# A change to a kernel

A Trainium2 kernel in Tile. Each change is traced through the code before it is run; then its result is given, and at the end why.

## The inputs

From the reference program:

~~~python
D_MODEL = 1024
BATCH = 1
SEQ = 2048
DEPTH = 1
CHUNK = 64
N_MIXERS = 2
CONV_WIDTH = 3
N_HEADS = 16
HEAD_DIM = D_MODEL // N_HEADS
LEFT_CHUNKS = 8
BAND = (LEFT_CHUNKS + 1) * CHUNK
MAX_REL_DIST = 256
N_REL = 2 * MAX_REL_DIST + 1
D_FF = (((8 * D_MODEL + 2) // 3 + 255) // 256) * 256
N_CONV_LAYERS = (DEPTH + N_MIXERS - 1) // N_MIXERS
N_ATTN_LAYERS = DEPTH // N_MIXERS
N_ADA = 6
RMS_EPS = 1e-6
NEG_INF = -1e30
kernel_name = "hybrid_conv_chunkattn_sandwich_adaln"
_drawn_inputs = setup_inputs
def setup_inputs(seed: int = 0) -> dict:
    key = jax.random.key(seed)
    ks = jax.random.split(key, 14)
    f32 = jnp.float32
    sd = D_MODEL ** -0.5
    x = jax.random.normal(ks[0], (BATCH, SEQ, D_MODEL), f32)
    c = jax.random.normal(ks[1], (BATCH, D_MODEL), f32)
    ada_w = jax.random.normal(ks[2], (DEPTH, D_MODEL, N_ADA * D_MODEL), f32) * (0.5 * sd)
    ada_b = jax.random.normal(ks[3], (DEPTH, N_ADA * D_MODEL), f32) * 0.02
    norm_gains = 1.0 + 0.02 * jax.random.normal(ks[4], (DEPTH, 4, D_MODEL), f32)
    conv_w_in = jax.random.normal(ks[5], (N_CONV_LAYERS, D_MODEL, 3 * D_MODEL), f32) * sd
    conv_w = jax.random.normal(ks[6], (N_CONV_LAYERS, CONV_WIDTH, D_MODEL), f32) * (CONV_WIDTH ** -0.5)
    conv_w_out = jax.random.normal(ks[7], (N_CONV_LAYERS, D_MODEL, D_MODEL), f32) * sd
    attn_w_qkv = jax.random.normal(ks[8], (N_ATTN_LAYERS, D_MODEL, 3 * D_MODEL), f32) * sd
    attn_rel_bias = jax.random.normal(ks[9], (N_ATTN_LAYERS, N_HEADS, N_REL), f32) * 0.1
    attn_w_out = jax.random.normal(ks[10], (N_ATTN_LAYERS, D_MODEL, D_MODEL), f32) * sd
    ffn_w_gate_up = jax.random.normal(ks[11], (DEPTH, D_MODEL, 2 * D_FF), f32) * sd
    ffn_w_down = jax.random.normal(ks[12], (DEPTH, D_FF, D_MODEL), f32) * (D_FF ** -0.5)
    return {"x": x, "c": c, "ada_w": ada_w, "ada_b": ada_b, "norm_gains": norm_gains,
            "conv_w_in": conv_w_in, "conv_w": conv_w, "conv_w_out": conv_w_out,
            "attn_w_qkv": attn_w_qkv, "attn_rel_bias": attn_rel_bias, "attn_w_out": attn_w_out,
            "ffn_w_gate_up": ffn_w_gate_up, "ffn_w_down": ffn_w_down}
def setup_inputs(seed=0):
    import zlib
    import numpy as np
    out = dict(_drawn_inputs(seed))
    spreads = {}
    factors = {'norm_gains': 3.769}
    for name, (base, spread) in spreads.items():
        noise = np.random.default_rng([zlib.crc32(name.encode()), seed]).standard_normal(out[name].shape)
        drawn = base * np.exp(spread * noise) if base else spread * noise
        out[name] = __import__('jax').numpy.asarray(drawn.astype(out[name].dtype))
    for name, factor in factors.items():
        out[name] = (out[name] * factor).astype(out[name].dtype)
    return out
~~~

## The kernel

This version passes the check below. Parts that the changes do not touch are left out, as marked.

~~~python
from contextlib import ExitStack
from functools import partial
import numpy as np
import concourse.bass as bass
import concourse.tile as tile
from concourse import mybir
from concourse._compat import with_exitstack
F32 = mybir.dt.float32
F32R = mybir.dt.float32r
AF = mybir.ActivationFunctionType
ALU = mybir.AluOpType
P = 128
D = 1024
T = 2048
FF = 2816
KD = D // P
NF = FF // P
FH = NF // 2
EPS = 1e-6
CH = 512
NU = 2
SUBS = ((0, 4), (4, 4), (8, 3))
LEAD = 3
UNSPLIT = {"P5": "c"}
EARLY = 5
WHOLE, BLOCKS, SUMS, HIGH, LOW = 5, 9, 7, 5, 4
NBIG, NWP, NRAW, NTMP, NRB = 17, 7, 16, 10, 2
VB, VG, VW, VC = 0, 48, 80, 104
FEATURES = {"P1": "A11", "P2": "A12", "P3": "S4", "P4": "A22", "P5": "S1", "P6": "S2", "P7": "S3"}
LEAD_TURN = ("P1", "P2", "P7", "P6", "P5", "P3", "P4")
STEP_TURN = ("P1", "P2", "P6", "P5", "P3", "P7", "P4")
# ... lines 32 to 47 left out
):
    nc = tc.nc
    class Engine:
        def __init__(self, engine):
            self.engine = engine
        def __getattr__(self, op):
            f = getattr(self.engine, op)
            def emit(*args, **kwargs):
                return tc.keep_in_program_order(f(*args, **kwargs))
            return emit
    V, A, PE, G, SP = map(Engine, (nc.vector, nc.scalar, nc.tensor, nc.gpsimd, nc.sync))
    const = ctx.enter_context(tc.tile_pool(name="const", bufs=1))
    bigs, pairs, raws, sb = (ctx.enter_context(tc.tile_pool(name=n, bufs=1)) for n in ("bigs", "pairs", "raws", "sb"))
    dram = ctx.enter_context(tc.tile_pool(name="dram", bufs=1, space=bass.MemoryType.DRAM))
    ps = ctx.enter_context(tc.tile_pool(name="ps", bufs=1, space=bass.MemoryType.PSUM))
    def big(name, dt=F32):
        return bigs.tile([P, 4, CH], dt, tag="big", bufs=NBIG, name=name)
    def raw(name):
        return raws.tile([P, CH], F32, tag="raw", bufs=NRAW, name=name)
    def pair(name):
        return pairs.tile([P, 2, CH], F32, tag="wp", bufs=NWP, name=name)
    def tmp(name):
        return sb.tile([P, CH + 2], F32, tag="tmp", bufs=NTMP, name=name)
    def small(n, name):
        return sb.tile([P, n], F32, tag="small", bufs=16, name=name)
    def bank(name):
        return ps.tile([P, CH], F32, tag="mm", bufs=8, name=name)
    now = [0]
    waiting = []
    def later(slots, f):
        waiting.append((now[0] + slots, len(waiting), f))
    def run(gen):
        def step():
            n = next(gen, None)
            if n is not None:
                later(n, step)
        step()
    def due():
        while True:
            ready = [w for w in waiting if w[0] <= now[0]]
            if not ready:
                return
            for w in sorted(ready, key=lambda w: w[:2]):
                waiting.remove(w)
                w[2]()
    def spare_bank():
        s = slots[min(int(now[0]), len(slots) - 1)]
        return s.ph.kind in ("in", "gu") or s.op not in ("P1", "P2")
    vt = const.tile([P, 112 + 24], F32, name="vt")[:, :112]
    A.dma_start(vt, vec)
    ident = const.tile([P, P], F32, name="ident")
    c_half = [tmp(f"c1_{h}")[:, :CH] for h in range(2)]
    for h in range(2):
        A.dma_start(c_half[h], c_row[:, h * CH : (h + 1) * CH].to_broadcast((P, CH)))
    A.dma_start(ident, eye)
    one = const.tile([P, P], F32, name="one")
    V.memset(one, 1.0)
    mean = const.tile([P, 1], F32, name="mean")
    V.memset(mean, 1.0 / D)
    mhalf = const.tile([P, 4], F32, name="mhalf")
    V.memset(mhalf, -0.5)
    carry = const.tile([P, KD, 2], F32, name="carry")
    V.memset(carry, 0.0)
    cact = const.tile([P, KD], F32, name="cact")
    A.activation(cact, vt[:, VC : VC + KD], AF.Silu)
    V.tensor_scalar(vt[:, VG : VG + 4 * KD], vt[:, VG : VG + 4 * KD], -0.5, None, ALU.mult)
    mA = [const.tile([P, KD], F32, name=f"mA{i}") for i in range(2)]
    mB = [const.tile([P, KD], F32, name=f"mB{i}") for i in range(2)]
    mG = [const.tile([P, KD], F32, name=f"mG{i}") for i in range(2)]
    def col(t, k):
        return t[:, k : k + 1]
    def columns(row, r, n=4):
        A.copy(r[0:1, : n * P], row[0:1, : n * P])
        for c in range(n):
            PE.transpose(row[:, c : c + 1], r[0:1, c * P : (c + 1) * P], ident[0:1, 0:1])
    def mods_later(ms, pace):
        s2 = {(m, h): sb.tile([P, KD], F32, tag="ms", bufs=4, name=f"ms{m}_{h}") for m in ms for h in range(2)}
        for h in range(2):
            half = slice(h * CH, (h + 1) * CH)
            row = raw(f"c{ms[0]}_{h}")
            SP.dma_start(row, c_row[:, half].to_broadcast((P, CH)))
            todo = [(m, n) for m in ms for n in range(KD)]
            tiles = {}
            def load(i, half=half, todo=todo, tiles=tiles):
                if i < len(todo):
                    m, n = todo[i]
                    tiles[i] = raw(f"ada{m}_{half.start}_{n}")
                    SP.dma_start(tiles[i], ada[m - 1, n][:, half])
            load(0)
            yield pace
            load(1)
            yield pace
            A.activation(row, row, AF.Silu)
            load(2)
            yield pace
            for i, (m, n) in enumerate(todo):
                load(i + 3)
                t = tiles.pop(i)
                V.tensor_tensor_reduce(t, t, row, 1.0, 0.0, ALU.mult, ALU.add, col(s2[m, h], n))
                yield pace
        for m in ms:
            i, which = m // 3, m % 3
            t = small(KD, f"mf{m}")
            V.tensor_tensor(t, s2[m, 0], s2[m, 1], ALU.add)
            b = vt[:, VB + m * KD : VB + (m + 1) * KD]
            if which == 0:
                V.tensor_tensor(mB[i], t, b, ALU.add)
            else:
                V.tensor_tensor(t, t, b, ALU.add)
                g = VG + (2 * i + which - 1) * KD
                if which == 1:
                    V.scalar_tensor_tensor(mA[i], t, 1.0, vt[:, g : g + KD], ALU.add, ALU.mult)
                else:
                    V.tensor_tensor(mG[i], t, vt[:, g : g + KD], ALU.mult)
            yield 1
    def root(v, name):
        p, t = small(4, name + "p"), small(4, name + "t")
        G.tensor_tensor(p, v, mhalf, ALU.pow)
        yield 1
        q = sb.tile([P, 4], F32, tag="q", bufs=8, name=name + "q")
        V.tensor_tensor(t, p, p, ALU.mult)
        V.tensor_tensor(t, t, v, ALU.mult)
        V.scalar_tensor_tensor(q, t, -3.0, p, ALU.add, ALU.mult)
        return q
    def at_once(gen):
        while True:
            try:
                next(gen)
            except StopIteration as e:
                return e.value
    def diagonal(q, name):
        dg = tmp(name + "d")
        for t in range(4):
            V.tensor_scalar(dg[:, t * P : (t + 1) * P], ident, q[:, t : t + 1], None, ALU.mult)
        return dg
    def spread(dg, name):
        ps_ = bank(name + "b")
        PE.matmul(ps_, one, dg[:, :CH], start=True, stop=True)
        rb = sb.tile([P, CH], F32, tag="rb", bufs=NRB, name=name + "r")
        A.copy(rb, ps_)
        return rb
    def spread_later(q, name, put, lag=4):
        dg = diagonal(q, name)
        yield lag
        put(spread(dg, name))
    def norm_of_sums(acc, name):
        st = bank(name + "s")
        for t in range(4):
            PE.matmul(st[:, t : t + 1], acc[:, t * P : (t + 1) * P], mean, start=True, stop=True)
        v = small(4, name + "v")
        V.tensor_scalar(v, st[:, :4], EPS, None, ALU.add)
        yield 1
        return (yield from root(v, name))
    def norm_of_rows(g, name, put):
        s = [small(4, f"{name}a{i}") for i in range(2)]
        rows = [(t, i) for t in range(4) for i in range(2)]
        xr = {}
        def load(k):
            if k < len(rows):
                t, i = rows[k]
                xr[k] = raw(f"xr{g}{t}{i}")
                r0 = g * CH + t * P
                SP.dma_start(xr[k], x[r0 : r0 + P, i * CH : (i + 1) * CH])
        load(0)
        yield 2
        for k, (t, i) in enumerate(rows):
            load(k + 1)
            yield 2
            A.activation(xr[k], xr[k], AF.Square, scale=1.0 / 32.0, accum_out=s[i][:, t : t + 1])
        yield 1
        v = small(4, name + "v")
        V.tensor_tensor(v, s[0], s[1], ALU.add)
        V.tensor_scalar(v, v, EPS, None, ALU.add)
        yield 1
        q = yield from root(v, name)
        yield 1
        yield from spread_later(q, name, put, 6)
    def scratch(shape, name):
        return dram.tile(shape, F32, name=name)
    ops = ("A11", "A12", "A22", "S1", "S2", "S3", "S4")
    y_d = [{o: scratch([P, 4, CH], f"y{u}{o}") for o in ops} for u in range(NU)]
    act_d = [{o: scratch([P, FH, CH], f"act{u}{o}") for o in ops} for u in range(NU)]
    z_d = [[scratch([P, KD, CH], f"z{u}{c}") for c in range(2)] for u in range(NU)]
    x1_d = [[scratch([P, KD, CH], f"x1{u}{c}") for c in range(2)] for u in range(NU)]
    z2_d = [[scratch([P, KD, CH], f"z2{u}{c}") for c in range(2)] for u in range(NU)]
    weights = {"in": w_in, "out": w_out, "gu": w_gu, "down": w_down}
    kept = {}
    def width(kind, grp):
        return P * (SUBS[grp // 4][1] if kind == "down" else 4)
    def load_block(kind, grp, b):
        n = width(kind, grp)
        t = raw(f"{kind}{grp}b{b}")
        SP.dma_start(t[:, :n], weights[kind][grp, b][:, :n])
        return t[:, :n]
    class Blocks:
        NEEDS = {"P1": ("11",), "P2": ("21",), "P7": ("12", "22"), "P6": ("12", "22", "11+")}
        AFTER = {"P5": ("P2", "P6")}
        FROM = {"11": 0, "12": 1, "22": 2, "21": 3, "11+": 0}
        def __init__(self, kind, grp):
            self.kind, self.grp, self.b, self.split, self.summed = kind, grp, {}, {}, set()
        def load(self, op):
            for i in self.NEEDS.get(op, ()):
                if i not in self.b:
                    self.b[i] = load_block(self.kind, self.grp, self.FROM[i])
        def sum(self, op):
            b = self.b
            if op in ("P7", "P6") and "T3" not in self.summed:
                self.summed.add("T3")
                V.tensor_tensor(b["12"], b["22"], b["12"], ALU.subtract)
            if op == "P6":
                V.tensor_tensor(b["11+"], b["12"], b["11+"], ALU.add)
            if op == "P5":
                V.tensor_tensor(b["21"], b["21"], b["11+"], ALU.subtract)
                V.tensor_tensor(b["11+"], b["22"], b["11+"], ALU.subtract)
        def operand(self, op):
            return self.b[{"P1": "11", "P2": "21", "P3": "22", "P4": "21", "P5": "11+", "P6": "11+", "P7": "12"}[op]]
    class Between(Blocks):
        TURN = ("P1", "P3", "P5", "P2", "P7", "P6", "P4")
        NEEDS = {"P1": ("11",), "P3": ("22",), "P5": ("12",), "P2": ("21",)}
        AFTER = {"P5": ("P1",), "P6": ("P5",), "P4": ("P2",)}
# ... lines 268 to 277 left out
        def operand(self, op):
            return self.b[{"P1": "11", "P3": "22", "P5": "11", "P2": "21", "P7": "12", "P6": "11", "P4": "21"}[op]]
    class Single:
        AFTER = {}
        def __init__(self, kind, grp, cols):
            self.kind, self.grp, self.cols = kind, grp, cols
        def load(self, op):
            self.t = raw(f"{self.kind}{self.grp}{op}")[:, : self.cols.stop - self.cols.start]
            if op in ("P1", "P2", "P3"):
                src = weights[self.kind][self.grp, {"P1": 0, "P2": 3, "P3": 2}[op]]
            else:
                src = kept[self.kind, self.grp, op]
            SP.dma_start(self.t, src[:, self.cols])
        def sum(self, op):
            pass
        def operand(self, op):
            return self.t
    def sums_later(kind, grps, pace):
        for grp in grps:
            n = width(kind, grp)
            def done(op, t, grp=grp, n=n):
                kept[kind, grp, op] = scratch([P, CH], f"k{kind}{grp}{op}")
                later(3, lambda: A.dma_start(kept[kind, grp, op][:, :n], t))
            b11, b12 = (load_block(kind, grp, b) for b in (0, 1))
            yield pace
            b22 = load_block(kind, grp, 2)
            yield pace
            G.tensor_tensor(b11, b12, b11, ALU.subtract)
            done("P5", b11)
            b21 = load_block(kind, grp, 3)
            yield pace
            G.tensor_tensor(b12, b22, b12, ALU.subtract)
            done("P7", b12)
            yield pace
            G.tensor_tensor(b22, b22, b11, ALU.subtract)
            done("P6", b22)
            yield pace
            G.tensor_tensor(b21, b21, b22, ALU.subtract)
            done("P4", b21)
            yield pace
    class Weight:
        def __init__(self, kind, grp, op, of, keep=False, ks=None, whole_words=False):
            self.whole_words = whole_words
            self.kind, self.grp, self.op, self.of, self.keep = kind, grp, op, of, keep
# ... lines 322 to 328 left out
        def whole(self):
            if self.of is None:
                self.w = pair(f"{self.kind}{self.grp}{self.op}k")
                SP.dma_start(self.w[:, :, : self.n], kept[self.key][:, :, : self.n])
        def blocks(self):
            if self.of:
                self.of.load(self.op)
        def sums(self):
            if self.of:
                for op in self.of.AFTER.get(self.op, ()):
                    advance("low", self.of.split[op].place)
                self.of.sum(self.op)
        def high(self):
            if self.of:
                self.t = self.of.operand(self.op)
                if self.whole_words:
                    return
                self.w = pair(f"{self.kind}{self.grp}{self.op}")
                A.copy(self.w[:, 0, : self.n].bitcast(F32R), self.t)
        def low(self):
            if self.of and not self.whole_words:
                w, n = self.w, self.n
                V.tensor_tensor(w[:, 1, :n].bitcast(F32R), self.t, w[:, 0, :n], ALU.subtract)
                if self.keep:
                    kept[self.key] = scratch([P, 2, CH], f"k{self.kind}{self.grp}{self.op}")
                    E, lag = (SP, 1) if self.kind == "gu" else (A, 2)
                    later(lag, lambda: E.dma_start(kept[self.key][:, :, :n], w[:, :, :n]))
# ... lines 356 to 368 left out
        def __init__(self, ph, n, op, sub=0):
# ... lines 370 to 404 left out
    class Group:
        def __init__(self, ph, n, what, i):
            self.ph, self.n, self.what, self.i = ph, n, what, i
            self.name = f"{ph.name}{what}{i}"
            self.done = set()
# ... lines 410 to 420 left out
        def act(self, tok):
            k, pos = self.i % FH, 2 * (self.i // FH)
            if k not in self.ph.y:
                self.ph.y[k] = big(f"{self.ph.name}a{k}")
            return self.ph.y[k][:, pos + tok, :]
# ... lines 426 to 447 left out
        def ready(self, c):
            self.done.add(c)
            getattr(self, "ready_" + self.what)(c)
# ... lines 451 to 463 left out
        def ready_C(self, c):
            self.ready_c(c, 4)
        def taps(self, u, j, pos):
# ... lines 467 to 471 left out
            def rest():
                V.scalar_tensor_tensor(t, u[:, 1 : CH + 1], w(1), t, ALU.mult, ALU.add)
                V.scalar_tensor_tensor(t, u[:, 0:CH], w(0), t, ALU.mult, ALU.add)
            lag = 2.5 if self.n < LEAD else 1.5
            later(lag, lambda: A.activation(t, u[:, 2:], AF.Copy, scale=w(2)))
            later(lag + (0.5 if self.n < LEAD else 1), rest)
        def ready_b(self, c):
            if self.n < LEAD:
                later(3, partial(self.gated, c))
            else:
                self.gated(c)
        def gated(self, c):
# ... lines 484 to 491 left out
            for pos, src in both:
                V.tensor_tensor(t[:, pos, :], src, t[:, pos, :], ALU.mult)
            own = self.n == len(ph.groups) - 1 and stay[ph.u]
            if c == "12":
                for op, pos in ("A11", 0), ("A12", 2):
                    if own:
                        later(0.5, partial(own[op][0], t[:, pos, :]))
                        later(1, partial(own[op][1], t[:, pos, :]))
                    else:
                        later(1, partial(store_operands, y_d[ph.u], self.i, (op, t[:, pos, :])))
            self.done.add("gated" + c)
            if {"gated12", "gated21"} <= self.done:
                run(sums(t, y_d[ph.u], self.i, f"{self.name}s", own))
        def ready_g(self, c):
            if c in ("11", "21"):
                t = self.c11 if c == "11" else self.c21
                later(2 if c == "11" else 1.5, lambda: A.activation(t, t, AF.Silu))
            elif c == "12":
                V.tensor_tensor(self.act(0), self.pa, self.c11, ALU.mult)
            if c == "21":
                later(2.5, self.last_g)
        def last_g(self):
            ph, k = self.ph, self.i % FH
            V.tensor_tensor(self.act(1), self.c21, self.c22, ALU.mult)
            if self.i >= FH:
                later(1, partial(store_operands, act_d[ph.u], k, ("A11", ph.y[k][:, 0, :]), ("A12", ph.y[k][:, 2, :])))
                run(sums(ph.y[k], act_d[ph.u], k, f"{self.name}s"))
        def ready_z(self, c):
            ph = self.ph
            tok, n = {"11": (0, self.i), "12": (0, self.i + 4), "21": (1, self.i), "22": (1, self.i + 4)}[c]
            z = ph.z(tok, n)
            if c == "12":
                A.copy(z, self.pa)
            ph.tiles_done[tok] += 1
            scaled_z = partial(A.activation, z, z, AF.Copy, scale=col(mG[1], n))
            if ph.last and ph.tiles_done[1] == KD:
                ph.sq = tmp("lastq")
                A.activation(ph.sq[:, :CH], z, AF.Square)
                scaled_z()
            else:
                add_square(ph.acc, tok, z, f"{ph.name}q{tok}{n}", V if ph.last and c == "21" else G, 0.5 if ph.last else 1)
                if ph.last and tok:
                    later(1, scaled_z)
            ph.tile_ready(tok, n, z)
            if ph.tiles_done[tok] == KD:
                ph.half_ready(tok)
    def add_square(acc, key, z, name, E=G, lag=1):
        if key not in acc:
            acc[key] = tmp(name)
            A.activation(acc[key][:, :CH], z, AF.Square)
        else:
            sq = tmp(name)
            A.activation(sq[:, :CH], z, AF.Square)
            later(lag, lambda: E.tensor_tensor(acc[key][:, :CH], acc[key][:, :CH], sq[:, :CH], ALU.add))
    def store_operands(d, k, *os):
        for o, src in os:
            SP.dma_start(d[o][:, k, :], src)
    stay = [{} for _ in range(NU)]
    def sums(t, d, k, name, own=None):
        s1, s2, s4 = (tmp(f"{name}{i}")[:, :CH] for i in (1, 2, 4))
        store = partial(store_operands, d, k)
        yield 1
        V.tensor_tensor(s1, t[:, 1, :], t[:, 3, :], ALU.add)
        later(3 if own else 0, partial(store, ("A22", t[:, 3, :])))
        yield 1
        V.tensor_tensor(s2, s1, t[:, 0, :], ALU.subtract)
        G.tensor_tensor(t[:, 1, :], t[:, 0, :], t[:, 1, :], ALU.subtract)
        if own:
            own["S1"][0](s1)
            later(2, partial(own["S1"][1], s1))
        else:
            store(("S1", s1))
        yield 1
        G.tensor_tensor(s4, t[:, 2, :], s2, ALU.subtract)
        if own:
            own["S2"][0](s2)
            later(1, partial(own["S2"][1], s2))
        else:
            store(("S2", s2))
# ... lines 571 to 574 left out
    def high(t, kn, name):
        hi = big(name + "h", F32R)
        A.copy(hi[:, :kn, :], t[:, :kn, :])
        return hi
    def low(t, hi, kn, name=None):
        lo = big(name + "l", F32R) if name else t.bitcast(F32R)
        V.tensor_tensor(lo[:, :kn, :], t[:, :kn, :], hi[:, :kn, :].bitcast(F32), ALU.subtract)
        return hi, lo
    def scaled(t, i, kk, rb, k4):
        V.scalar_tensor_tensor(t[:, k4, :], t[:, k4, :], col(mA[i], kk * 4 + k4), rb, ALU.mult, ALU.mult)
    def shifted(t, i, kk, k4):
        A.activation(t[:, k4, :], t[:, k4, :], AF.Identity, bias=col(mB[i], kk * 4 + k4))
    class Features:
        def __init__(self, ph, src, rb, i):
            self.ph, self.src, self.rb, self.i, self.t, self.hi = ph, src, rb, i, {}, {}
            self.place = {"a": (0, 0), "b": (0, 1), "c": (1, 0), "d": (1, 1)}
        def load(self, *keys):
            for key in keys:
                self.t[key] = big(f"{self.ph.name}{key}")
                self.src(self.t[key], *self.place[key])
        def scale(self, key, k4s=range(4)):
            tok, kk = self.place[key]
            for k4 in k4s:
                scaled(self.t[key], self.i, kk, self.rb[tok], k4)
        def shift(self, key, k4s=range(4)):
            for k4 in k4s:
                shifted(self.t[key], self.i, self.place[key][1], k4)
        def s1(self):
            V.tensor_tensor(self.t["c"], self.t["c"], self.t["d"], ALU.add)
        def s4(self):
            V.tensor_tensor(self.t["b"], self.t["b"], self.t["a"], ALU.subtract)
        SOURCE = {"A11": "a", "A12": "b", "S3": "e", "S2": "a", "S1": "c", "S4": "b", "A22": "d"}
        def high(self, op):
            self.hi[op] = high(self.t[self.SOURCE[op]], 4, self.ph.name + op)
        def low(self, op):
            self.ph.A[op, 0] = low(self.t[self.SOURCE[op]], self.hi[op], 4, self.ph.name + op)
        def upper(self, op, shift=False, less=None):
            t, name = self.t[self.SOURCE[op]], self.ph.name + op
            A_ = self.ph.A[op, 0] = big(name + "h", F32R), big(name + "l", F32R)
# ... lines 614 to 620 left out
        def s3(self):
            self.t["e"] = big(f"{self.ph.name}e")
            self.upper("S3", less=("a", "c"))
        def lower(self, op, k4s):
            t, (hi, lo) = self.t[self.SOURCE[op]], self.ph.A[op, 0]
            for k4 in k4s:
                V.tensor_tensor(lo[:, k4, :], t[:, k4, :], hi[:, k4, :].bitcast(F32), ALU.subtract)
    def normalized(f, at, early):
        for op, off, step in (
            ("P1", -12, partial(f.load, "a")), ("P1", -9, partial(f.scale, "a")),
            ("P1", -8, partial(f.upper, "A11", True)), ("P1", -7, partial(f.lower, "A11", (0, 1))),
            ("P1", -6, partial(f.lower, "A11", (2, 3))),
            ("P2", -11, partial(f.load, "b")), ("P2", -9, partial(f.scale, "b", (0, 1))),
            ("P2", -8, partial(f.scale, "b", (2, 3))),
            ("P2", -7, partial(f.upper, "A12", True)), ("P2", -6, partial(f.lower, "A12", (0, 1))),
            ("P2", -5, partial(f.lower, "A12", (2, 3))),
            ("P7", -11, partial(f.load, "c")), ("P7", -8, partial(f.scale, "c")), ("P7", -7, partial(f.shift, "c")),
            ("P7", -6, f.s3), ("P7", -5, partial(f.lower, "S3", (0, 1))), ("P7", -4, partial(f.lower, "S3", (2, 3))),
            ("P6", -12, partial(f.load, "d")), ("P6", -7, partial(f.scale, "d")), ("P6", -6, partial(f.shift, "d")),
            ("P6", -5, f.s1), ("P6", -4, partial(f.upper, "S2", less=("c", "a"))),
            ("P6", -4, partial(f.lower, "S2", (0, 1))), ("P6", -3, partial(f.lower, "S2", (2, 3))),
            ("P5", -6, partial(f.high, "S1")), ("P5", -5, partial(f.low, "S1")),
            ("P3", -8, f.s4), ("P3", -6, partial(f.high, "S4")), ("P3", -5, partial(f.low, "S4")),
            ("P4", -7, partial(f.high, "A22")), ("P4", -6, partial(f.low, "A22")),
        ):
            at(op, off - early, step)
    def loaded(ph, slots, first):
        d = (y_d if ph.kind == "out" else act_d)[ph.u]
        tiles = {}
        for n, s in enumerate(slots):
            if s.n == 0:
# ... lines 652 to 657 left out
                def load(op=op, k0=k0, k=k, t=tiles[op, s.key], name=name):
                    if not t:
                        t[0] = big(name)
                    SP.dma_start(t[0][:, k, :], d[op][:, k0 + k.start : k0 + k.stop, :])
                def upper(k=k, t=tiles[op, s.key], name=name):
                    if len(t) < 2:
                        t[1] = big(name + "h", F32R)
                    A.copy(t[1][:, k, :], t[0][:, k, :])
                def lower(op=op, key=s.key, k=k, t=tiles[op, s.key]):
                    lo = t[0].bitcast(F32R)
                    V.tensor_tensor(lo[:, k, :], t[0][:, k, :], t[1][:, k, :].bitcast(F32), ALU.subtract)
                    ph.A[op, key] = t[1], lo
                if ph.kind == "out" and op in ("A11", "A12", "S1", "S2"):
                    if s.sub == 0:
                        def last(t=tiles[op, s.key], name=name):
                            if not t:
                                t.update({0: big(name), 1: big(name + "h", F32R)})
                            return [x[:, KD // 2 - 1, :] for x in (t[1], t[0].bitcast(F32R))]
                        def upper_of(src, last=last):
                            A.copy(last()[0], src)
                        def lower_of(src, last=last):
                            hi, lo = last()
                            V.tensor_tensor(lo, src, hi.bitcast(F32), ALU.subtract)
# ... lines 681 to 693 left out
    slots, first, own = [], {}, {}
    for ph in phases:
        ph.last = ph is phases[-1]
        own[ph.name] = s = resident(ph) if ph.kind in ("in", "gu") else lockstep(ph)
        ph.y, ph.parts, ph.acc, ph.tiles_done = {}, {}, {}, [0, 0]
        if slots and slots[-1].ph.kind in ("in", "gu"):
            first[ph.name] = len(slots) - 2
            slots[-2:] = s[:2] + slots[-2:] + s[2:]
        else:
            first[ph.name] = len(slots)
            slots += s
    events = {}
    def schedule(slot, f):
        events.setdefault(max(slot, 0), []).append(f)
    order, of = [], {}
    in_between = {"in1": [("gu", g) for g in range(LEAD)]}
    extra = {}
    for name, groups in in_between.items():
        extra[name] = [Weight(k, g, op, b, True) for k, g in groups for b in [Between(k, g)]
                       for op in Between.TURN]
    count = {}
    position = []
    for s in slots:
        ph = s.ph
        if ph.kind in ("out", "down"):
            w = Weight(ph.kind, s.grp, s.op, None, ks=s.ks)
        elif s.n < LEAD and ph.name != "in0" or ph.name == "in1" and s.g.i == 2:
            w = Weight(ph.kind, s.grp, s.op, None)
        else:
            b = of.setdefault((ph.name, s.n), Blocks(ph.kind, s.grp))
            w = Weight(ph.kind, s.grp, s.op, b, ph.name == "in0" and s.g.i in (1, 2),
                       whole_words=ph.name == "in0" and s.n < LEAD and s.op in UNSPLIT)
        s.w = w
        position.append(len(order))
        order.append(w)
        if s.n >= LEAD and extra.get(ph.name) and len(position) > 7 * LEAD + 2 * (EARLY - LEAD):
            n = count[ph.name] = count.get(ph.name, 0) + 1
            total = 7 * (len(ph.groups) - LEAD)
            every = 7 * len(in_between[ph.name])
            while extra[ph.name] and every - len(extra[ph.name]) < (0.6 * n if n < total / 3 else n * every / (total - 6)):
                order.append(extra[ph.name].pop(0))
    position += [len(order) - 1] * 16
    for i, w in enumerate(order):
        w.place = i
    steps = {"whole": [0, WHOLE], "blocks": [0, BLOCKS], "low": [0, LOW], "high": [0, HIGH], "sums": [0, SUMS]}
    BEFORE = {"low": "high", "high": "sums", "sums": "blocks"}
    def advance(step, to):
        st = steps[step]
        while st[0] <= to:
            if step in BEFORE:
                advance(BEFORE[step], st[0])
            getattr(order[st[0]], step)()
            st[0] += 1
    def supply(i):
        for step, (_, ahead) in steps.items():
            advance(step, position[i + ahead])
    rb1 = {}
    def put(d, key, rb):
        d[key] = rb
    def after_out(ph, tok):
        u = ph.u
        rb = {}
        yield 7
        q = yield from norm_of_sums(ph.acc[tok], f"n{u}{tok}")
        yield (24 if u == 0 else 34) + 8 * tok
        yield from spread_later(q, f"n{u}{tok}", partial(put, rb, 0))
        acc = {}
        tiles = {}
        def load(k):
            z, xt = raw(f"zz{u}{tok}{k}"), raw(f"xx{u}{tok}{k}")
            SP.dma_start(z, z_d[u][tok][:, k, :])
            SP.dma_start(xt, xt_d[u * 2 + tok, k // 4][:, (k % 4) * CH : (k % 4 + 1) * CH])
            tiles[k] = z, xt
        load(0)
        yield 1
        load(1)
        yield 2
        for k in range(KD):
            if k + 2 < KD:
                load(k + 2)
            z, xt = tiles.pop(k)
            V.scalar_tensor_tensor(z, z, col(mG[0], k), rb[0], ALU.mult, ALU.mult)
            V.tensor_tensor(xt, xt, z, ALU.add)
            later(2, partial(add_square, acc, 0, xt, f"nq{u}{tok}{k}"))
            later(3, partial(A.dma_start, x1_d[u][tok][:, k, :], xt))
            yield 2
        yield 7
        rb1[u, tok] = yield from norm_of_sums(acc[0], f"m{u}{tok}")
    def after_down(ph, tok):
        u = ph.u
        rb = {}
        if ph.last and tok:
            yield 1
            yield from last_half(ph)
            return
        yield 4 if ph.last else 7
        q = yield from norm_of_sums(ph.acc[tok], f"o{u}{tok}")
        if not ph.last:
            yield 22 + 10 * tok
        yield from spread_later(q, f"o{u}{tok}", partial(put, rb, 0), 2 if ph.last else 4)
        tiles = {}
        def load(k):
            xt = raw(f"xo{u}{tok}{k}")
            SP.dma_start(xt, x1_d[u][tok][:, k, :])
            if ph.last:
                z = ph.z(tok, k)
            else:
                z = raw(f"zo{u}{tok}{k}")
                SP.dma_start(z, z2_d[u][tok][:, k, :])
            tiles[k] = z, xt
        load(0)
        yield 1
        load(1)
        yield 2
        for k in range(KD):
            if k + 2 < KD:
                load(k + 2)
            z, xt = tiles.pop(k)
            V.scalar_tensor_tensor(z, z, col(mG[1], k), rb[0], ALU.mult, ALU.mult)
            V.tensor_tensor(xt, xt, z, ALU.add)
            later(1, partial(A.dma_start, out_tile(u, tok, k), xt))
            yield 1.5 if ph.last else 2
    def out_tile(u, tok, k):
        return out[u * 2 + tok, k // 4][:, (k % 4) * CH : (k % 4 + 1) * CH]
    ON_PE = (4, 5, 6, 7, 0)
    def last_half(ph):
        u, tok = ph.u, 1
        sums = {}
        def add_x(k):
            sums[k] = bank(f"lastx{k}")
            PE.matmul(sums[k], ident, ph.xt[k], start=True, stop=False, skip_group_check=True)
        st = bank("lasts")
        for k in ON_PE[:2]:
            add_x(k)
        for i, sq in enumerate((ph.acc[tok], ph.sq)):
            for t in range(4):
                PE.matmul(col(st, 4 * i + t), sq[:, t * P : (t + 1) * P], mean, start=True, stop=True)
        for k in ON_PE[2:]:
            add_x(k)
        v = small(4, "lastv")
        V.tensor_scalar(v, st[:, :4], EPS, None, ALU.add)
        V.tensor_tensor(v, v, st[:, 4:8], ALU.add)
        dg = diagonal(at_once(root(v, "last")), "last")
        b = bank("lastb")
        PE.matmul(b, one, dg[:, :CH], start=True, stop=True)
        for k in ON_PE + tuple(k for k in range(KD) if k not in ON_PE):
            z, xt = ph.z(tok, k), ph.xt[k]
            V.tensor_tensor(z, z, b, ALU.mult)
            if k in ON_PE:
                PE.matmul(sums[k], ident, z, start=False, stop=True, skip_group_check=True)
                A.copy(xt, sums[k])
                A.dma_start(out_tile(u, tok, k), xt)
            else:
                V.tensor_tensor(xt, xt, z, ALU.add)
                SP.dma_start(out_tile(u, tok, k), xt)
        yield
    def before_last(ph):
        ph.xt = {}
        for k in range(KD):
            ph.xt[k] = raw(f"xl{k}")
            SP.dma_start(ph.xt[k], x1_d[ph.u][1][:, k, :])
    for ph in phases:
        if ph.kind not in ("out", "down"):
            continue
        ph.zt = {}
        def z(tok, n, ph=ph):
            if (tok, n // 4) not in ph.zt:
                ph.zt[tok, n // 4] = big(f"{ph.name}z{tok}{n // 4}")
            return ph.zt[tok, n // 4][:, n % 4, :]
        def tile_ready(tok, n, zt, ph=ph):
            if not ph.last:
                d = (z_d if ph.kind == "out" else z2_d)[ph.u][tok]
                later(1, partial(SP.dma_start, d[:, n, :], zt))
        def half_ready(tok, ph=ph):
            run((after_out if ph.kind == "out" else after_down)(ph, tok))
        ph.z, ph.tile_ready, ph.half_ready = z, tile_ready, half_ready
    def from_xt(u):
        return lambda t, tok, kk: SP.dma_start(t, xt_d[u * 2 + tok, kk].rearrange("p (a b) -> p a b", a=4))
    def start():
        ph = phases[0]
        rb, mods, rows, xr = {}, {}, {}, {}
        f = Features(ph, from_xt(0), rb, 0)
        s2 = [sb.tile([P, KD], F32, tag="ms", bufs=4, name=f"ms1_{h}") for h in range(2)]
        two = lambda ap: ap.rearrange("p (a b) -> p a b", a=2)
        pair_of = lambda t, i: t[:, 2 * i : 2 * i + 2, :]
        def load_rows(tok):
            xr[tok] = [big(f"xr{tok}_{i}") for i in range(2)]
            for r in range(4):
                r0 = tok * CH + r * P
                SP.dma_start(pair_of(xr[tok][r // 2], r % 2), two(x[r0 : r0 + P, :]))
        def load_scale(q):
            t = mods[1, q] = big(f"ada1_{q}")
            for i in range(2):
                SP.dma_start(pair_of(t, i), two(ada[0, 2 * q + i]))
        def load_shift(q):
            t = mods[0, q] = big(f"ada0_{q}")
            for i in range(2):
                SP.dma_start(pair_of(t, i), two(ada1[2 * q + i]))
        sq = {}
        def squares(tok, rs):
            if tok not in sq:
                sq[tok] = small(4, f"a{tok}")
            for r in rs:
                t = pair_of(xr[tok][r // 2], r % 2)
                A.activation(t, t, AF.Square, scale=1.0 / 32.0, accum_out=col(sq[tok], r))
        def factor(tok, meanwhile=lambda: None):
            v = small(4, f"v{tok}")
            V.tensor_scalar(v, sq[tok], EPS, None, ALU.add)
            steps = root(v, f"r{tok}")
            next(steps)
            meanwhile()
            return diagonal(at_once(steps), f"r{tok}")
        def shifts(q):
            t = mods[0, q].rearrange("p a b -> p (a b)").rearrange("p (k n) -> p k n", k=KD)
            rows[q] = bank(f"pms{q}")
            for k in range(KD):
                PE.matmul(rows[q][0:1, :256], col(cact, k), t[:, k, :], start=k == 0, stop=k == KD - 1)
        def turned(q):
            columns(rows[q], mods[0, q][:, 0, :], 2)
        def scales(q, i):
            for h in range(2):
                t = mods[1, q][:, 2 * i + h, :]
                V.tensor_tensor_reduce(t, t, c_half[h], 1.0, 0.0, ALU.mult, ALU.add, col(s2[h], 2 * q + i))
        def fold(q):
            n = slice(2 * q, 2 * q + 2)
            t = small(2, f"mf{q}")
            V.tensor_tensor(t, s2[0][:, n], s2[1][:, n], ALU.add)
            V.tensor_tensor(t, t, vt[:, VB + KD + n.start : VB + KD + n.stop], ALU.add)
            V.scalar_tensor_tensor(mA[0][:, n], t, 1.0, vt[:, VG + n.start : VG + n.stop], ALU.add, ALU.mult)
            V.tensor_tensor(mB[0][:, n], rows[q][:, :2], vt[:, VB + n.start : VB + n.stop], ALU.add)
        def mult(key, k4):
            t = f.t[key][:, k4, :]
            V.tensor_tensor(t, t, rb[f.place[key][0]], ALU.mult)
        def shift(key, k4):
            t, k = f.t[key][:, k4, :], f.place[key][1] * 4 + k4
            A.activation(t, t, AF.Identity, bias=col(mB[0], k), scale=col(mA[0], k))
        def upper(op, k4):
            if (op, 0) not in ph.A:
                ph.A[op, 0] = big(f"{ph.name}{op}h", F32R), big(f"{ph.name}{op}l", F32R)
            A.copy(ph.A[op, 0][0][:, k4, :], f.t[f.SOURCE[op]][:, k4, :])
        def lower(op, k4):
            hi, lo = ph.A[op, 0]
            V.tensor_tensor(lo[:, k4, :], f.t[f.SOURCE[op]][:, k4, :], hi[:, k4, :].bitcast(F32), ALU.subtract)
        def products(first, ks, ns=range(3)):
            for k in ks:
                for n in ns:
                    multiply(slots[first + n], (k,), follow=False)
        def follow(first, ns=range(3)):
            for n in ns:
                slots[first + n].g.after(slots[first + n].op)
        def passed(i):
            now[0] = i
            due()
# ... lines 947 to 966 left out
        def split(key, op, ks):
            for k in ks:
                shift(key, k)
                upper(op, k)
                lower(op, k)
        w = tmp("w")[:, :CH]
        V.memset(w, 1.0)
        b = bank("wb")
        def warm(n):
            for _ in range(n):
                PE.matmul(b, one, w, start=True, stop=True)
# ... lines 978 to 981 left out
        dg = factor(0)
        rb[0] = spread(dg, "r0")
# ... lines 984 to 1037 left out
        dg = at_once(steps)
# ... lines 1039 to 1041 left out
        dg = diagonal(dg, "r1")
        products(5, range(2), range(1))
        rb[1] = spread(dg, "r1")
# ... lines 1045 to 1071 left out
        def e(k):
            V.tensor_tensor(f.t["e"][:, k, :], f.t["a"][:, k, :], f.t["c"][:, k, :], ALU.subtract)
            upper("S3", k)
# ... lines 1075 to 1106 left out
        ph.whole = {op: f.t[key] for op, key in UNSPLIT.items()}
# ... lines 1108 to 1113 left out
        for i, step in ((15, partial(f.high, "S4")), (16, partial(f.low, "S4")),
                        (17, partial(f.high, "A22")), (18, partial(f.low, "A22")),
                        (22, partial(f.high, "S1")), (23, partial(f.low, "S1"))):
            schedule(i, step)
    for ph in phases[1:]:
        f = first[ph.name]
        if ph.kind in ("out", "down"):
            loaded(ph, own[ph.name], f)
            continue
        turn = {}
        for i, s in enumerate(slots):
            if s.ph is ph and s.n == 0 and s.op not in turn:
                turn[s.op] = i
        def at(op, off, fn, turn=turn):
            schedule(turn[op] + off, fn)
        if ph.kind == "in":
            rb_in = {}
            for tok in range(2):
                g = ph.u * 2 + tok
                schedule(f - 69 + 26 * tok, lambda g=g, tok=tok: run(norm_of_rows(g, f"r{g}", partial(put, rb_in, tok))))
            normalized(Features(ph, from_xt(ph.u), rb_in, 0), at, 0)
        else:
            rb = {}
            src = lambda t, tok, kk, u=ph.u: SP.dma_start(t, x1_d[u][tok][:, kk * 4 : kk * 4 + 4, :])
            for tok, op in ((0, "P1"), (1, "P7")):
                go = lambda u=ph.u, tok=tok, rb=rb: run(spread_later(rb1[u, tok], f"h{u}{tok}", partial(put, rb, tok)))
                at(op, -14 - 2 * ph.u, go)
            normalized(Features(ph, src, rb, 1), at, 2 * ph.u)
    schedule(24, lambda: run(sums_later("out", range(4), 2)))
    schedule(first["gu0"] + 64, lambda: run(sums_later("down", range(12), 1.1)))
    schedule(first["out0"] - 2, lambda: run(mods_later((3,), 1.25)))
    schedule(first["out0"] - 23, lambda: run(mods_later((2,), 1.0)))
    schedule(first["in1"] + 60, lambda: run(mods_later((4,), 1.25)))
    schedule(first["down0"] + 22, lambda: run(mods_later((5,), 2)))
    schedule(first["down1"] + 73, lambda: before_last(phases[-1]))
    def multiply(s, ks=None, follow=True):
        g, op = s.g, s.op
        ks = ks or s.ks
        if s.first and op in ("P1", "P2", "P7") and ks[0] == 0:
            t = bank(f"{s.ph.name}{op}_{s.n}")
            setattr(g, {"P1": "pa", "P2": "pb", "P7": "pd"}[op], t)
        acc = {"P2": "pb", "P7": "pd", "P4": "pd"}.get(op, "pa")
        acc = getattr(g, acc)
        if s.w.whole_words:
            for k in ks:
                PE.matmul(acc, s.w.t[:, k * P : (k + 1) * P], s.ph.whole[op][:, k, :], start=False,
                          stop=k == s.ks[-1], skip_group_check=True)
            if follow:
                g.after(op)
            return
        hi, lo = s.ph.A[FEATURES[op], s.key]
        begin = s.first and op in ("P1", "P2", "P7")
        last = s.last and ks[-1] == s.ks[-1]
        for k in ks:
            c = slice((k - s.ks[0]) * P, (k - s.ks[0] + 1) * P)
            wh, wl = s.w.w[:, 0, c].bitcast(F32R), s.w.w[:, 1, c].bitcast(F32R)
            PE.matmul(acc, wh, hi[:, k, :], start=begin and k == 0, stop=False, skip_group_check=True)
            PE.matmul(acc, wl, hi[:, k, :], start=False, stop=False, skip_group_check=True)
            PE.matmul(acc, wh, lo[:, k, :], start=False, stop=last and k == ks[-1], skip_group_check=True)
        if last and follow:
            g.after(op)
    start()
    for i, s in enumerate(slots):
        if i < 3 * LEAD + 2 * (EARLY - LEAD):
            continue
# ... lines 1179 to 1189 left out
def kernel(x, c, ada_w, ada_b, norm_gains, conv_w_in, conv_w, conv_w_out,
           attn_w_qkv, attn_rel_bias, attn_w_out, ffn_w_gate_up, ffn_w_down):
    import concourse.bacc as bacc
    from concourse.bass_utils import run_bass_kernel_spmd
    cont = np.ascontiguousarray
    asn = np.asarray
    def blocks(w, pairs, subs):
        w = asn(w)
        half = w.shape[0] // 2
        r = np.zeros((len(subs) * len(pairs), 4, P, CH), np.float32)
        for s, (k0, kn) in enumerate(subs):
            for n, (c1, c2) in enumerate(pairs):
                for b, (h, c) in enumerate(((0, c1), (0, c2), (1, c2), (1, c1))):
                    t = w[h * half + k0 * P : h * half + (k0 + kn) * P, c * P : (c + 1) * P]
                    r[s * len(pairs) + n, b, :, : kn * P] = t.reshape(kn, P, P).transpose(1, 0, 2).reshape(P, kn * P)
        return r
# ... lines 1206 to 1224 left out
    args = [nc.dram_tensor(n, a.shape, F32, kind="ExternalInput").ap() for n, a in arrays.items()]
    args.append(nc.dram_tensor("out_d", (T // CH, 2, P, 4 * CH), F32, kind="ExternalOutput").ap())
# ... lines 1227 to 1232 left out
~~~

## The check

Each version is built for the chip and then run in the instruction-level simulator with its race detector on. The run must end, and the outputs must be finite and agree with the reference within bounds. A version can fail by a data race, a semaphore race, a deadlock, NaN or inf, wrong values, a read of memory that it has not written, or a refusal by the build. The simulator fills memory that was never written with NaN and refuses most reads of bytes that still belong to an earlier tile. Tile gives a tile its slot at its first write; tiles of one tag take their slots in the order in which the code first writes them, while other ready work may be reordered; a deadlock over slots is found when the kernel is built. The race detector takes semaphore waits and drains, with what follows from them, as order. Queue order serves between TensorE's matmuls and transposes, except in the row-tile case below; on another engine it does not order a compute instruction's write after an earlier compute instruction's read, whatever the distance. It also counts as data races, when nothing orders them, two engines on one PSUM bank and 32-partition quadrant, reads included; two matmuls from different row tiles of one tiling mode into one bank and quadrant; and two Pool instructions in which different Q7 cores both read or both write the same 16 partitions, the cores being counted from each operand's start partition. A wait on an engine's compute instruction covers its earlier compute instructions. Most reads of SBUF or PSUM bytes last written under another tensor's name are refused, padding included.

## Change 1, to the kernel above

~~~diff
--- before.py
+++ after.py
@@ -1142,7 +1142,7 @@
     schedule(24, lambda: run(sums_later("out", range(4), 2)))
     schedule(first["gu0"] + 64, lambda: run(sums_later("down", range(12), 1.1)))
     schedule(first["out0"] - 2, lambda: run(mods_later((3,), 1.25)))
-    schedule(first["out0"] - 23, lambda: run(mods_later((2,), 1.0)))
+    schedule(first["out0"] - 34, lambda: run(mods_later((2,), 1.2)))
     schedule(first["in1"] + 60, lambda: run(mods_later((4,), 1.25)))
     schedule(first["down0"] + 22, lambda: run(mods_later((5,), 2)))
     schedule(first["down1"] + 73, lambda: before_last(phases[-1]))
~~~

### Trace

1. The single hunk alters one line: the start of `mods_later((2,), ...)` moves from slot `first["out0"] - 23` to `first["out0"] - 34`, and its pace from 1.0 to 1.2. Touched: tag "ms" (bufs=4), tag "raw" (16), tag "small" (16), `mG[0]`, the SP, Activation and Vector queues, and DRAM inputs `c_row` and `ada[1, n]`. No shape or index changes.

2. Duration. For one m, each h does `load(0)`, yield, `load(1)`, yield, Silu and `load(2)`, yield, then 8 reductions with a yield each: 11 yields. Two halves give 22 yields. Old: start f-23, 22 slots, fold at f-1, where f is `first["out0"]`. New: 22 x 1.2 = 26.4 slots at least, fold at f-34+26.4 = f-7.6 or later.

3. Who reads `mG[0]`, and is it written first? The writer is `V.tensor_tensor(mG[i], t, vt[:, g : g + KD], ALU.mult)` with m=2: i=0, which=2. The reader is `V.scalar_tensor_tensor(z, z, col(mG[0], k), rb[0], ...)` in `after_out`, which starts after out0 tiles complete. The write at the fold precedes it in program order. That closes by an earlier write.

4. Index check: g = VG + (0 + 2 - 1)*8 = 56, so columns 56 to 64, inside the 112 columns and scaled by -0.5 at the start. `ada[m - 1, n]` is `ada[1, n]`, unchanged.

5. Tag "ms" has 4 slots. `s2` takes 2 per m. `start` takes 2 for `ms1_h`, last read in `fold(q)` inside `start`. m=2 takes two, first written at its first reduction. The m=3 generator starts at f-2: formerly m=2 folded at f-1, overlapping m=3. Each use remains two at a time, and the order ms1, ms2, ms3 is kept.

6. Does f-34 fall below the loop's first slot? Slots for in0 come first: `len(ph.groups)` is about 8, seven ops each, giving 56, and f = 56 - 2 = 54 if `resident` makes 7 slots per group. Its body is left out. Then f-34 = 20 and f-23 = 31. The main loop skips `i < 3 * LEAD + 2 * (EARLY - LEAD)` = 9 + 4 = 13. Slot 20 is after 13, so the event fires. A negative value would be clamped by `max(slot, 0)` to slot 0, which the main loop skips. Slot 20 clears 13 by seven.

7. Tag "raw" has 16 slots and a tile in program order must find its predecessor 16 back released. Could a new demand in slots 20 to 31 produce a cycle? The consumers in that window include in0 blocks (up to 5 per group, loaded BLOCKS=9 ahead), `sums_later("out", range(4), 2)` from slot 24, and `norm_of_rows` at `first["in1"] - 69`. `sums_later` has per group 6 yields of 2, so 4 groups last 48 slots: 24 to 72. The old window 31 to 53 lay wholly inside that; the new one, 20 to 46.4, lies mostly inside. Peak concurrency with `sums_later` is therefore of the same kind.

8. Live raw tiles of mods: one row for 11 yields plus three or four ada tiles. At pace 1.2, a tile lives from `load(i+3)` to its reduction, 3.6 slots or more. Blocks for a group live from load 9 positions ahead to the last `sum`, `high` or `low`, roughly 5 to 16 slots.

9. Is there a cycle over raw slots? A new tile T waits for the release of tile T-16. If T-16's last reader is emitted after T's write in program order, the SP queue blocks, and the reader must not depend on anything behind T on SP. The row is the oldest long-lived tile: row for h=0 is written at slot 20, with its last reader at slot 20 + 12 = 32 at the earliest. Allocations over 12 slots: mods 8 ada tiles, blocks 5 per 7 slots gives about 9, `sums_later` from slot 24 up to 4 by slot 30, about 21 in all. That exceeds 16.

10. What was that count in the old placement? Row at 31, last reader at 41: 8 ada, about 7 blocks, about 4 for sums, or 19 to 20, also past 16. So a count past 16 between write and last reader is present in the passing code; slot selection is therefore not a strict ring. Tile takes any free slot of the tag, so the simultaneous live number decides.

11. Live count in the new window: row 1, ada 4, blocks about 5 for one group plus up to 3 of the next, sums_later 4 (b11 and b12 stored 3 slots later, b22, b21). Sum near 16 to 17 at worst. Old window: the same 1 + 4 + 8 + 4, with shorter ada lifetimes. In slots 20 to 24 no `sums_later` exists, so it is lighter. Weights `w11+`, `Single` or left-out `sum` parts are not resolved; the peak cannot be formed exactly.

12. The phase between the two generators changes: the old loads fell at whole slots, the new do not all. `ada` tiles are released by Vector reductions needing only SP loads and Silu, so a full tag delays but does not by itself cycle, unless the blocking reader is later in the Vector order than an instruction waiting for the blocked load. In order emission, a tile written while all 16 live tiles have readers emitted later would deadlock if none of those readers can run without it.

13. Early risk: in0 slots from 13 on need `Blocks` raws at `position[i + 9]`; `ph.xt` and `norm_of_rows` are elsewhere (`first["in1"] - 69` is about 54 + 56 - 69 = 41 and up, depending on out0's left-out slot count). With the new window ending at 46.4 rather than 53, overlap with `norm_of_rows` shrinks.

14. Tag "small": `mf2` is one more short tile, written and read inside one step. Races on `mG[0]` and `row` are covered by Tile's dependencies.

15. Weighing: values and order of producers hold. The riskiest item is the raw tag between slots 24 and 46, where a slot deadlock at build is possible but the simultaneous count resembles the old window. The write of `mG[0]` in `mods_later` ahead of `after_out` closes the value question. Forecast: passes, with deadlock the main alternative.

Verdict before the run: it passes the check (chance of passing: 66 in 100).

### Result

The version deadlocked.

~~~text
DeadlockException: Deadlock detected!
Tile xr201_1661 (needed by I-1662, InstDMACopy from kernel.py::56) is waiting for a slot of tag 'raw' of pool 'raws' (bufs=16); all of that tag's slots are held by ada2_0_1_1568, ada2_0_2_1604, ada2_0_3_1649, c2_0_1521, in7b3_1290, in8b0_1513, in8b1_1509, in8b2_1511, in8b3_1457, in9b0_1622, in9b3_1652, out2b0_1528, out2b1_1530, out2b2_1578, out2b3_1630, xr200_1601.
If the tiles on a line above must be live at the same time, raise bufs= for their tag or give some of them another tag.
  line 1227, in kernel: with tile.TileContext(nc) as tc:
~~~

## Trying a fix

Sixteen "raw" tiles are held when xr201_1661 of norm_of_rows needs a slot: c2_0 and ada2_0_1 to ada2_0_3, seven in7, in8 and in9 blocks, out2b0 to out2b3, and xr200. That is 4 + 7 + 4 + 1; xr201 would be the seventeenth. In mods_later, load(i + 3) leaves three ada tiles behind every reduction, and it writes a fourth before the reduction frees one. Starting at first["out0"] - 34 sets those loads beside out2's four blocks and the two-deep xr stream; the pace of 1.2 stretches their lives. SP stops at xr201, while later instructions must release the holders. SBUF leaves no evident room for another buffer, so the repair lowers the moved generator's own demand, keeping its start and pace.

~~~diff
--- before.py
+++ after.py
@@ -121,5 +121,5 @@
         for c in range(n):
             PE.transpose(row[:, c : c + 1], r[0:1, c * P : (c + 1) * P], ident[0:1, 0:1])
-    def mods_later(ms, pace):
+    def mods_later(ms, pace, narrow=False):
         s2 = {(m, h): sb.tile([P, KD], F32, tag="ms", bufs=4, name=f"ms{m}_{h}") for m in ms for h in range(2)}
         for h in range(2):
@@ -136,13 +136,18 @@
             load(0)
             yield pace
-            load(1)
+            if not narrow:
+                load(1)
             yield pace
             A.activation(row, row, AF.Silu)
-            load(2)
+            if not narrow:
+                load(2)
             yield pace
             for i, (m, n) in enumerate(todo):
-                load(i + 3)
+                if not narrow:
+                    load(i + 3)
                 t = tiles.pop(i)
                 V.tensor_tensor_reduce(t, t, row, 1.0, 0.0, ALU.mult, ALU.add, col(s2[m, h], n))
+                if narrow:
+                    load(i + 1)
                 yield pace
         for m in ms:
@@ -1143,5 +1148,5 @@
     schedule(first["gu0"] + 64, lambda: run(sums_later("down", range(12), 1.1)))
     schedule(first["out0"] - 2, lambda: run(mods_later((3,), 1.25)))
-    schedule(first["out0"] - 34, lambda: run(mods_later((2,), 1.2)))
+    schedule(first["out0"] - 34, lambda: run(mods_later((2,), 1.2, True)))
     schedule(first["in1"] + 60, lambda: run(mods_later((4,), 1.25)))
     schedule(first["down0"] + 22, lambda: run(mods_later((5,), 2)))
~~~

The moved generator now holds its row and one ada tile, and each next load follows the reduction that frees its predecessor. At the reported point the demand becomes 2 + 7 + 4 + 2 = 15. With a likely peak of eight blocks for in0 it reaches 16, which still fits. Values and reduction order stay. The remaining risk is a block peak of nine or more, since the slot order is in left-out lines, or another tag's deadlock that this one hid. Chance of passing: 79 in 100.

The patched version passed the check.

The run confirms that one ada tile ahead in the moved job ends the deadlock with start and pace kept; the block peak of eight was a guess at left-out lines, and it was not run on a chip. "leaves three ada tiles behind every reduction" fails at the row's end: `if i < len(todo)` stops loading after tile 7. Given up is its deeper prefetch; the other `mods_later` calls keep theirs.

## Why change 1 failed

The rule comes from the message and the check: Tile gives a slot at the first write, so a load that finds all slots of its tag held waits, and the release of at least one of those slots must not depend on work behind it. Here `keep_in_program_order` holds later loads behind `xr201`. The `Square` that releases `xr200` and the reduction that releases `ada2_0_1` are both emitted after that load. The message does not print the rest of the chain.

What protected these lines before was timing. With likely 12 groups in in0, `first["out0"]` is 82, so m=2 started at slot 59, and none of its tiles existed yet when `xr201` was loaded; the change moved it to 48.

On a chip. The build stops while the instructions are being ordered, so no program exists and nothing reaches a chip.

The trace in hindsight. Step 6 went wrong: "`len(ph.groups)` is about 8". The shape `3 * D_MODEL` gives 24 column tiles, likely two per group and so 12 groups, and the window is then about 48 to 81, against 59 to 81 before, not 20 to 46.4.

Steps 7 and 13 inherit this, as do the windows used in steps 9 to 12. Steps 7 and 9 also make a tile wait for the one 16 back, which step 10 rightly drops. Step 8 gives the row 11 yields, but its last reader comes after 10. Step 11's "In slots 20 to 24 no `sums_later` exists, so it is lighter" describes slots that the job does not touch. Overlap with `sums_later` (24 to 72) grows from about 13 slots to 24. The claim that overlap with `norm_of_rows` "shrinks" does not hold for its g=2 job: that start does not move while the new job begins earlier, and `xr200` and `xr201` in the message are its tiles.

Step 11 reached "16 to 17 at worst" without any `xr` tile, gave the old window nearly the same total, and took that as reassurance.

Step 12 described the right deadlock condition, but it was never applied to `load(k + 1)` or `load(i + 3)`, each emitted before an earlier tile's reader. Step 15 named the tag, then let resemblance to the old window decide. The patched version shows that the window itself could stay once the job held fewer tiles.

To carry over. When a change shifts the start or pace of a background loader sharing a tag, derive the absolute slot from the shapes, then add the live tiles of every job using that tag at each slot, including loads issued before the previous tile's reader. A sum above `bufs` only delays a load where some holder can still be released without it; it deadlocks where no holder can.
